# A change to a kernel

A Trainium2 kernel in raw Bass. Each change is traced through the code before it is run; then its result is given, and at the end why.

## The inputs

From the reference program:

~~~python
D_MODEL = 1024
BATCH = 1
SEQ = 256
DEPTH = 2
GRID_W = 64
N_META = 16
HEAD_DIM = 64
N_Q_HEADS = D_MODEL // HEAD_DIM
N_KV_HEADS = 4
GROUP = N_Q_HEADS // N_KV_HEADS
QKV_WIDTH = (N_Q_HEADS + 2 * N_KV_HEADS) * HEAD_DIM
Q_BLOCK = 128
ROPE_AXIS = HEAD_DIM // 2
ROPE_THETA = 10000.0
D_RNN = D_MODEL
N_RG_BLOCKS = 4
RG_BW = D_RNN // N_RG_BLOCKS
CONV_W = 4
CONV_LEFT = 2
RG_C = 8.0
D_FF = 2816
N_ATTN = (DEPTH + 1) // 2
N_REC = DEPTH // 2
NORM_EPS = 1e-6
kernel_name = "hybrid_gqa_rglru_macaron_encoder"
_drawn_inputs = setup_inputs
def setup_inputs(seed: int = 0) -> dict:
    key = jax.random.key(seed)
    ks = jax.random.split(key, 20)
    nrm = lambda k, shape, fan_in: jax.random.normal(k, shape, jnp.float32) * (fan_in ** -0.5)
    a0 = jax.random.uniform(ks[14], (N_REC, 2, D_RNN), jnp.float32, 0.9, 0.999)
    return {
        "x": jax.random.normal(ks[0], (BATCH, SEQ, D_MODEL), jnp.float32),
        "meta_tokens": jax.random.normal(ks[1], (N_META, D_MODEL), jnp.float32),
        "norm_gains": 1.0 + 0.05 * jax.random.normal(ks[2], (DEPTH, 6, D_MODEL), jnp.float32),
        "ffn_w_in": nrm(ks[3], (DEPTH, 2, D_MODEL, 2 * D_FF), D_MODEL),
        "ffn_w_out": nrm(ks[4], (DEPTH, 2, D_FF, D_MODEL), D_FF),
        "attn_w_qkv": nrm(ks[5], (N_ATTN, D_MODEL, QKV_WIDTH), D_MODEL),
        "attn_q_gain": 1.0 + 0.05 * jax.random.normal(ks[6], (N_ATTN, HEAD_DIM), jnp.float32),
        "attn_k_gain": 1.0 + 0.05 * jax.random.normal(ks[7], (N_ATTN, HEAD_DIM), jnp.float32),
        "attn_w_o": nrm(ks[8], (N_ATTN, N_Q_HEADS * HEAD_DIM, D_MODEL), N_Q_HEADS * HEAD_DIM),
        "rec_w_in": nrm(ks[9], (N_REC, D_MODEL, 2 * D_RNN), D_MODEL),
        "rec_conv_w": nrm(ks[10], (N_REC, CONV_W, D_RNN), CONV_W),
        "rec_conv_b": 0.01 * jax.random.normal(ks[11], (N_REC, D_RNN), jnp.float32),
        "rec_gate_w": nrm(ks[12], (N_REC, 2, 2, N_RG_BLOCKS, RG_BW, RG_BW), RG_BW),
        "rec_gate_b": 0.01 * jax.random.normal(ks[13], (N_REC, 2, 2, D_RNN), jnp.float32),
        "rec_lambda": jnp.log(a0) - jnp.log1p(-a0),
        "rec_w_out": nrm(ks[15], (N_REC, D_RNN, D_MODEL), D_RNN),
    }
def setup_inputs(seed=0):
    import zlib
    import numpy as np
    out = dict(_drawn_inputs(seed))
    spreads = {}
    factors = {'rec_conv_b': 4.296, 'rec_gate_b': 34.252}
    for name, (base, spread) in spreads.items():
        noise = np.random.default_rng([zlib.crc32(name.encode()), seed]).standard_normal(out[name].shape)
        drawn = base * np.exp(spread * noise) if base else spread * noise
        out[name] = __import__('jax').numpy.asarray(drawn.astype(out[name].dtype))
    for name, factor in factors.items():
        out[name] = (out[name] * factor).astype(out[name].dtype)
    return out
~~~

## The kernel

This version passes the check below. Parts that the changes do not touch are left out, as marked.

~~~python
from contextlib import ExitStack
import numpy as np
import concourse.bass as bass
from concourse import mybir
ALU = mybir.AluOpType
ACT = mybir.ActivationFunctionType
F32 = mybir.dt.float32
F32R = mybir.dt.float32r
AX_X = mybir.AxisListType.X
P = 128
D = 1024
KC = D // P
SEQ = 256
META = 16
L = SEQ + META
FF = 2816
FC = FF // P
HD = 64
NKV = 4
GROUP = 4
QT_N = D // P
KT_N = NKV * HD // P
QKT = KT_N + QT_N
# ... lines 24 to 29 left out
WEIGHT_SLOTS = 4
UNIT_TILES = 16
OUT_K = (6, 6, 5, 5)
TOK = [(0, P), (P, P), (2 * P, L - 2 * P)]
KT = 96
KTOK = [0, KT, L - KT]
OVERLAP = 2 * KT - KTOK[2]
FFN_IN_UNITS = FC
FFN_OUT_UNITS = 4 * len(OUT_K)
FFN_UNITS = FFN_IN_UNITS + FFN_OUT_UNITS
U_QKV = FFN_UNITS
U_WO = U_QKV + 6
U_FFN = [0, U_WO + 4, U_WO + 4 + FFN_UNITS, 0]
# ... lines 43 to 45 left out
U_FFN[3] = U_ROUT + 4
# ... lines 47 to 64 left out
    plan, last = [], {0: 0, 1: 0, 2: 0}
# ... lines 66 to 113 left out
def build(nc, x, meta, gains, ffn_in, ffn_out, w_qkv, q_gain, k_gain, w_o, rec_in, conv_w, conv_b,
          gate_w, gate_b, lam, rec_out, consts, out):
    ctx = ExitStack()
    with ctx:
# ... lines 118 to 122 left out
        with nc.sbuf_tensor("rout_x", [P, 2, KC * L], F32) as rout_x:
            pass
        xh, xl = sb("xh", [P, KC, L], F32R), sb("xl", [P, KC, L], F32R)
        raw = sb("raw", [P, WEIGHT_SLOTS, UNIT_TILES * P])
        with nc.sbuf_tensor("rout_w", [P, 2, WEIGHT_SLOTS, UNIT_TILES * P], F32) as rout_w:
            pass
        wh = sb("wh", [P, WEIGHT_SLOTS, UNIT_TILES * P], F32R)
        wl = sb("wl", [P, WEIGHT_SLOTS, UNIT_TILES * P], F32R)
# ... lines 131 to 142 left out
        rc_pre = sb("rc_pre", [KT, 3])
# ... lines 144 to 155 left out
        qg = sb("qg", [P, 2])
# ... lines 157 to 160 left out
        with nc.sbuf_tensor("ah", [P, FC, L], F32R) as ah, nc.sbuf_tensor("al", [P, FC, L], F32R) as al:
            pass
        with nc.sbuf_tensor("tok_in", [P, 3, D], F32) as tok_in, nc.sbuf_tensor("vrow", [96, 2, P], F32) as vrow:
            pass
        with nc.sbuf_tensor("qt", [P, QT_N, L], F32) as qt, nc.sbuf_tensor("kd", [P, NKV, L], F32) as kd, \
                nc.sbuf_tensor("vt", [KT, 3, NKV * HD], F32) as vt, nc.sbuf_tensor("pt", [KT, 2, 3, GROUP, L], F32) as pt:
            pass
        with nc.sbuf_tensor("xc", [P, NB, 2, L], F32) as xc, nc.sbuf_tensor("gr", [P, BLOCKS_HELD, 2, 2, L], F32) as gr, \
                nc.sbuf_tensor("gi", [P, BLOCKS_HELD, 2, 2, L], F32) as gi, nc.sbuf_tensor("gw", [P, BLOCKS_HELD, 2, 2, L], F32) as gw:
# ... lines 170 to 172 left out
                nc.psum_tensor("weighed", [P, 512], F32) as weighed, nc.psum_tensor("score_even", [P, 2, 512], F32) as score_even:
            pass
# ... lines 175 to 181 stand in the diff
        head_mean_w = cst[:, C_BONES:C_BONES + 2]
        mean_w = cst[:, C_ONES:C_ONES + 1]
        cos = cst[:, C_COS:C_COS + L]
        sin = cst[:, C_SIN:C_SIN + L]
        qp, qs, qn, qc = tmp[:, 0:2, :], tmp[:, 2:4, :], tmp[:, 4:6, :], tmp[:, 6:8, :]
        gp, sl, up, aa = qp, qs, qn, qc
# ... lines 188 to 196 left out
        wh_ready, w_ready, out_unit_used = sem("wh_ready"), sem("w_ready"), sem("out_unit_used")
# ... lines 198 to 206 left out
        qk_done, q_squared, q_gained, q_sum, q_step, q_root, q_rot, q_cos, q_sin, q_roped, q_spread, q_final = (sem(n) for n in (
            "qk_done", "q_squared", "q_gained", "q_sum", "q_step", "q_root", "q_rot", "q_cos", "q_sin", "q_roped", "q_spread", "q_final"))
        v_done, rsq_ready, v_ready, k_dup = (sem(n) for n in ("v_done", "rsq_ready", "v_ready", "k_dup"))
# ... lines 210 to 222 left out
        norm_q_sum, norm_q_root, norm_q_ready, shift_ready = (sem(n) for n in ("norm_q_sum", "norm_q_root", "norm_q_ready", "shift_ready"))
# ... lines 224 to 232 left out
        def slot(u):
            return u % WEIGHT_SLOTS
# ... lines 235 to 241 left out
        X_OF_FFN = (0, 2, 3, 5)
# ... lines 243 to 258 left out
        def _(sp):
# ... lines 260 to 264 left out
            def ffn(n):
                u0 = U_FFN[n]
# ... lines 267 to 288 left out
            def last_out(vout):
                sp.wait_ge(pv_done, 2 * NKV)
                sp.wait_ge(xr_done, KC)
                sp.dma_start(last_gain, gains[1, 5:6, :].broadcast_to([P, D])).then_inc(s_gain, 16)
                for half in range(2):
                    for j, kn in enumerate(LAST_K):
                        u = U_LAST + len(LAST_K) * half + j
                        sp.wait_ge(w_ready, u - WEIGHT_SLOTS + 1)
                        dst = raw[:, slot(u), 0:kn * 512].rearrange("p (k c) -> p k c", k=kn)
                        sp.dma_start(dst, vout[:, 4 * j:4 * j + kn, 512 * half:512 * half + 512]).then_inc(landed[slot(u)], 16)
            def vectors():
# ... lines 300 to 303 left out
                for row, gain in ((V_QG, q_gain), (V_KG, k_gain)):
                    sp.dma_start(vrow[row:row + 1, 1, :].rearrange("a (n p) -> a n p", n=2),
                                 gain.rearrange("(a b p) -> a b p", a=1, b=1).broadcast_to([1, 2, HD])).then_inc(s_vec, 16)
                sp.dma_start(cst[:, C_ROT:C_N], consts[:, C_ROT:C_N]).then_inc(s_rope, 16)
            sp.dma_start(tok_in[0:L - 2 * P, 2, :], x[2 * P - META:SEQ, :]).then_inc(s_xin, 16)
            sp.dma_start(tok_in[META:P, 0, :], x[0:P - META, :]).then_inc(s_xin, 16)
# ... lines 310 to 316 stand in the diff
                load(U_WO + j, 0, KC, v[:, :, 256 * j:256 * j + 256])
            ffn(1)
            ffn(2)
            v = rec_in.rearrange("(k p) c -> p k c", p=P)
            for j, what in enumerate(REC_ORDER):
# ... lines 322 to 324 left out
                else:
                    sp.wait_ge(w_ready, u - WEIGHT_SLOTS + 1)
                if what[0] == "g":
                    dst = raw[:, slot(u), :].rearrange("p (g k c) -> p g k c", g=4, k=2)
                    for g in range(4):
                        sp.dma_start(dst[:, g], gate_w[g // 2, g % 2, n].rearrange("(k p) c -> p k c", p=P)).then_inc(landed[slot(u)], 16)
                else:
                    c0 = (D if what[0] == "x" else 0) + 256 * n
                    dst = raw[:, slot(u), :].rearrange("p (k c) -> p k c", k=KC)
                    sp.dma_start(dst, v[:, :, c0:c0 + 256]).then_inc(landed[slot(u)], 16)
# ... lines 335 to 338 left out
            def next_input(j, col):
                u = U_FFN[3] + j
                sp.dma_start(raw[:, slot(u), :].rearrange("p (k c) -> p k c", k=KC), vin[:, :, col:col + 256]).then_inc(landed[slot(u)], 16)
# ... lines 342 to 346 left out
            sp.wait_ge(w_ready, U_REC + REC_ORDER.index("e2") + 1)
# ... lines 348 to 350 left out
            sp.wait_ge(w_ready, U_REC + REC_ORDER.index("e3") + 1)
# ... lines 352 to 356 left out
            for t in range(2):
                for half in range(2):
                    cols = slice(D // 2 * half, D // 2 * (half + 1))
# ... lines 360 to 363 left out
        def _(pe):
            def product(dst, u, tile, mh, ml, first, last):
                a = wh[:, slot(u), tile * P:(tile + 1) * P]
                b = wl[:, slot(u), tile * P:(tile + 1) * P]
                pe.matmul(dst, b, mh, start=first, stop=False)
                pe.matmul(dst, a, ml, start=False, stop=False)
                return pe.matmul(dst, a, mh, start=False, stop=last)
# ... lines 371 to 387 stand in the diff
                if done is not None and k == KC - 1:
                    for product_done in last:
                        product_done.then_inc(done, 1)
                return last
            def first_tiles(tiles):
                for k in range(KC):
                    if k % 4 == 0:
                        pe.wait_ge(w_ready if k else w_half, 1)
                    pe.wait_ge(xh_ready, k + 1)
                    for dst, u, m in tiles:
                        a, b = (v[:, slot(u), (2 * k + m) * P:(2 * k + m + 1) * P] for v in (wh, wl))
                        pe.matmul(dst, b, xh[:, k, :], start=k == 0, stop=False)
# ... lines 400 to 411 left out
            def mean_of_h(n):
                pe.wait_ge(hacc_step, 8 * n + 8)
                for c, a in enumerate(KTOK):
                    last = pe.matmul(SUM_PRE[0:KT, SC + c:SC + c + 1], hacc[:, a:a + KT], mean_w, start=True, stop=True)
                last.then_inc(pre_sum, 1)
            def spread_r(n):
                pe.wait_ge(rc_ready, n + 1)
                spread(SUM_PRE, rc_pre).then_inc(r_spread, 1)
            def ffn(n):
                u0, f0, x0, t0, pj = U_FFN[n], n * FC, X_OF_FFN[n] * KC, FFN_T0[n], X_OF_FFN[n]
                tiles = [[(bank[ffn_banks(m)[part]][:, t0:L], u0 + part, m) for m in range(2)] for part in range(2)]
                if n == 0:
                    first_tiles(tiles[0])
                for step in ([tiles[0] + tiles[1]] if n else tiles[1:]):
                    for k in range(KC):
                        if k == 0 and n == 0:
                            pe.wait_ge(w_half, 2)
                        elif k == (0 if n else 4):
                            pe.wait_ge(w_ready, step[-1][1] + 1)
# ... lines 431 to 437 stand in the diff
                def mtile(u, it, m, banks, f, before):
                    if before is not None:
                        pe.wait_ge(up_scaled, before + 1 + WEIGHT_SLOTS * it)
                    for part in range(2):
                        if m == 0:
                            pe.wait_ge(w_ready, u + 1 + part + WEIGHT_SLOTS * it)
# ... lines 444 to 450 stand in the diff
                    for j in range(2):
                        m = 2 * p + j
                        before = {2: None, 3: f0, 4: f0 + 1}.get(m, f0 + m - 2)
                        mtile(u0 + 2 * p, it, j, ffn_banks(m), f0 + m, before)
# ... lines 455 to 473 left out
                def group(g, it, banks, check):
                    k0 = 0
                    for j, kn in enumerate(OUT_K):
                        pe.wait_ge(w_ready, v0 + 4 * g + j + 1 + WEIGHT_SLOTS * it)
                        for m in range(2):
                            if check and j == 0:
                                pe.wait_ge(mg_ready, 8 * pj + 2 * g + m - 1 + 2 * it)
                            for k in range(kn):
                                if g == 0 and m == 0:
                                    pe.wait_ge(a_ready, f0 + k0 + k + 1)
# ... lines 484 to 535 left out
            def last_out(f0):
                def rows(half, t, j, k):
                    f, u = 4 * j + k, U_LAST + len(LAST_K) * half + j
                    if half == 0 and t == 0:
                        pe.wait_ge(a_ready, f0 + f + 1)
# ... lines 541 to 547 left out
                for half in range(2):
                    for j in range(n - 1 - half):
                        pe.wait_ge(w_ready, U_LAST + n * half + j + 1)
# ... lines 551 to 554 left out
                    pe.wait_ge(w_ready, U_LAST + n * half + n)
# ... lines 556 to 558 left out
                                last = rows(half, t, j, k)
                        last.then_inc(y_done, 1)
# ... lines 561 to 572 stand in the diff
                    dst = SUM_PRE[:, SC + 3:SC + 8]
                    for half in range(2):
                        pe.matmul(dst[:, 2 * half:2 * half + 2], hacc[:, P * half:P * half + P], mean_w.broadcast_to([P, 2]), start=True, stop=True)
                    for g in range(GROUP):
                        last = pe.matmul(dst[32 * g:32 * g + 32, 4:5], hacc[:, L - 32:L], mean_w, start=True, stop=True)
                    last.then_inc(norm_q_sum, 1)
                def head_means(t):
                    pe.wait_ge(q_squared, t + 1)
                    if t:
                        pe.wait_ge(q_step, 3 * t - 2)
                    if t < KT_N:
                        for c, a in enumerate(KTOK):
                            last = pe.matmul(QSUM[0:KT, 2 * c:2 * c + 2], qs[:, t % 2, a:a + KT], head_mean_w, start=True, stop=True)
                    else:
                        for half in range(2):
                            pe.matmul(QSUM[:, 2 * half:2 * half + 2], qs[:, t % 2, P * half:P * half + P], head_mean_w, start=True, stop=True)
                        for e in range(2):
                            o = HD * (t % 2) + 32 * e
                            last = pe.matmul(QSUM[o:o + 32, 4:5], qs[:, t % 2, L - 32:L], head_mean_w[:, e:e + 1], start=True, stop=True)
                    last.then_inc(q_sum, 1)
                def rotate(t):
                    pe.wait_ge(q_gained, t + 1)
                    if t:
                        pe.wait_ge(q_sin, t)
                    pe.matmul(ROTB[:, 0:L // 2], rotm, qp[:, t % 2, 0:L // 2], start=True, stop=True)
                    pe.matmul(ROTB[:, L // 2:L], rotm, qp[:, t % 2, L // 2:L], start=True, stop=True).then_inc(q_rot, 1)
                def spread_scale(t):
                    pe.wait_ge(q_step, 3 * t + 3)
                    if t:
                        pe.wait_ge(q_final, t)
                    spread(QSCALE, hs[:, t].rearrange("p c g -> p (c g)"), 2).then_inc(q_spread, 1)
                def scores(s):
                    j, q = divmod(s, STEPS_S)
                    if s >= 2:
                        pe.wait_ge(p_exp, first_tile(s - 1))
                    dst = SCORE[s % 2]
                    if q == 0:
                        pe.wait_ge(q_roped, KT_N + 2 * j + 2)
                        for g in range(GROUP):
                            o = HD * (g % 2)
                            last = pe.matmul(dst[32 * g:32 * g + 32, 0, 0:L], qt[o:o + HD, 2 * j + g // 2, L - 32:L],
                                             kd[o:o + HD, j, :], start=True, stop=True)
                    else:
                        j, i, half = pair_of(s)
                        for keys in (slice(0, L // 2), slice(L // 2, L)):
                            for e in range(2):
                                o = HD * e
                                last = pe.matmul(dst[:, e, keys], qt[o:o + HD, 2 * j + i, P * half:P * half + P],
                                                 kd[o:o + HD, j, keys], start=True, stop=True)
                    last.then_inc(s_done, 1)
                def turn(s):
                    for i, (e, b, placed) in enumerate(TURN[s]):
# ... lines 625 to 627 left out
                        for c, k0 in enumerate(KTOK):
                            last = pe.transpose(flipped[0:KT, b, P * c:P * c + P], prow[:, 2 * (s % 2) + e, k0:k0 + KT], ident)
                        last.then_inc(t_done, 1)
                def weigh(s):
# ... lines 632 to 635 left out
                    cols = slice(P, L) if half else slice(0, P)
                    for c in range(3):
                        for e in range(2):
                            last = pe.matmul(weighed[HD * e:HD * e + HD, cols], vt[:, c, HD * j:HD * j + HD],
                                             pt[:, j % 2, c, 2 * i + e, cols], start=c == 0, stop=c == 2, skip_group_check=True)
# ... lines 641 to 689 stand in the diff
                weigh(STEPS - 1)
            def begin_wo(k0, k1):
                pe.wait_ge(w_ready, U_WO + 1)
                if k0 == 0:
                    pe.wait_ge(p_exp, first_tile(STEPS - 1))
                for k in range(k0, k1):
                    pe.wait_ge(o_ready, k + 1)
                    for m in range(2):
                        product(bank[PROJ_BANKS[1][0][m]][:, 0:L], U_WO, 2 * k + m, xh[:, k, :], xl[:, k, :], k == 0, False)
            def exact(dst, w, x, first, last):
                n = x.shape[-1] // 2
                for half in range(2):
                    cols = slice(half * n, half * n + n)
                    done = pe.matmul(dst[:, cols], w, x[:, cols], start=first and half == 0, stop=last, skip_group_check=True)
                return done
            def recurrent():
                t0 = PROJ_T0[4]
                banks_read = {"x3": (xr_scaled, 4), "e0": (xr_scaled, 6), "e1": (xr_scaled, 8), "e2": (e_scaled, 2), "e3": (e_scaled, 4)}
                pe.wait_ge(w_ready, U_REC + 2)
# ... lines 709 to 714 left out
                for j, what in enumerate(REC_ORDER[2:], 2):
                    n, u = int(what[1]), U_REC + j
                    if what[0] == "g":
                        if n == 0:
                            keep_warm(4, bank[6])
                        pe.wait_ge(landed[slot(u)], landed_at[u])
# ... lines 721 to 784 left out
        def _(act):
            def high(u, it, kn=KC, freed=None, units=1):
                act.wait_ge(landed[slot(u)], landed_at[u] + 16 * it)
                if freed is not None:
                    act.wait_ge(*freed)
                act.activation(wh[:, slot(u), 0:kn * 256], raw[:, slot(u), 0:kn * 256], ACT.Copy).then_inc(wh_ready, units)
# ... lines 791 to 833 left out
            def ffn(n, after):
                u0, f0, t0, pj = U_FFN[n], n * FC, FFN_T0[n], X_OF_FFN[n]
# ... lines 836 to 905 left out
            def copy_h(i):
                t, half = divmod(i, 2)
                act.wait_ge(h_turned, i + 1)
                act.activation(h_tok[:, t, 512 * half:512 * half + 512], bank[6][:, :], ACT.Copy).then_inc(h_turned_copied, 1)
            def last_out():
# ... lines 911 to 913 left out
                def squares(half, t):
# ... lines 915 to 917 left out
                    act.activation(junk, last_bank(half, t)[:, :], ACT.Square, accum_out=ysq[:, t, half:half + 1]).then_inc(y_squared, 1)
# ... lines 919 to 923 left out
                for t in range(2):
# ... lines 925 to 927 left out
                    act.activation(yrt[:, t, 1:2], ysq[:, t, 1:2], ACT.Sqrt, scale=4.0 / D, bias=yrt[:, t, 0:1]).then_inc(y_root, 1)
            def projection(pj, u0):
                for g in range(4):
                    square_tile(pj, 2 * g, PROJ_BANKS[pj][g][0])
                    square_tile(pj, 2 * g + 1, PROJ_BANKS[pj][g][1])
                    if g < 3:
                        high(u0 + g + 4, 0)
                root_of_projection(pj)
            def attention():
                def squared(t):
# ... lines 938 to 949 stand in the diff
                        v = hs[:, t].rearrange("p c g -> p (c g)")
                    else:
                        a, n = factor_columns(t)
                        v = hq[:, a:a + n]
                    act.activation(v, v, ACT.Sqrt, bias=EPS).then_inc(q_root, 1)
# ... lines 955 to 974 stand in the diff
                    if s >= 2:
                        act.wait_ge(t_done, first_tile(s - 1))
                    for e, a in enumerate(range(first_tile(s), first_tile(s + 1))):
                        act.activation(prow[:, 2 * (s % 2) + e, :], SCORE[s % 2][:, e, 0:L], ACT.Exp,
                                       scale=hq[:, factor_column(a):factor_column(a) + 1], bias=shift[:, a:a + 1],
                                       accum_out=rsum[:, a:a + 1]).then_inc(p_exp, 1)
                def place(s):
                    j, q = divmod(s, STEPS_S)
                    act.wait_ge(t_done, first_tile(s + 1))
                    if q == 0:
                        if j >= 2:
                            act.wait_ge(pv_done, 2 * j - 2)
                        src = flipped[0:KT, TURN[s][0][1], 0:3 * P].rearrange("p (c g q) -> p c g q", c=3, g=GROUP)[:, :, :, 16:32]
                        act.activation(pt[:, j % 2, :, :, 2 * P:L], src, ACT.Copy).then_inc(pt_ready, 1)
                    else:
                        j, i, half = pair_of(s)
                        b0, b1 = sorted(b for e, b, placed in TURN[s])
                        src = flipped[0:KT, b0:b1 + 1, 0:3 * P].rearrange("p g (c q) -> p g c q", c=3)
                        dst = pt[:, j % 2, :, 2 * i:2 * i + 2, P * half:P * half + P].rearrange("p c g q -> p g c q")
                        act.activation(dst, src, ACT.Copy).then_inc(pt_ready, 1)
                exponents(0)
# ... lines 996 to 1001 stand in the diff
            def recurrent():
                def unit_high(what, freed, units):
                    high(U_REC + REC_ORDER.index(what), 0, KC, freed, units)
# ... lines 1005 to 1013 left out
                def tangents(n):
# ... lines 1015 to 1017 left out
                    for d in range(2):
                        for i in range(2):
                            act.activation(gw[:, n % BLOCKS_HELD, d, i, :], gr[:, n % BLOCKS_HELD, d, i, :], ACT.Tanh,
                                           scale=c4[:, d, 2 * n + i:2 * n + i + 1]).then_inc(tanh_done, 1)
                def exponents(n):
                    act.wait_ge(tanh_done, 4 * n + 4)
                    for d in range(2):
                        for i in range(2):
                            v = gr[:, n % BLOCKS_HELD, d, i, :]
                            act.activation(v, v, ACT.Exp, scale=c8[:, d, 2 * n + i:2 * n + i + 1]).then_inc(exp_done, 1)
                def input_scale(n):
                    for d in range(2):
                        act.wait_ge(rec_step, 4 * n + 2 * d + 2)
                        v = gw[:, n % BLOCKS_HELD, d]
                        act.activation(v, v, ACT.Sqrt, scale=-1.0).then_inc(root_done, 1)
# ... lines 1033 to 1071 left out
            def recurrent_out():
                t0 = PROJ_T0[4]
                for m in range(KC):
# ... lines 1075 to 1077 left out
                    act.activation(sqb[:, m % 2, t0:L], rout_dst(m), ACT.Square).then_inc(sq_ready, 1)
                    act.activation(mg[:, m, t0:L], rout_dst(m), ACT.Copy, scale=vec_a[:, g:g + 1]).then_inc(mg_ready, 1)
# ... lines 1080 to 1087 left out
            def high_half(u, i):
                act.wait_ge(landed[slot(u)], landed_at[u])
                cols = slice(i * KC * P, (i + 1) * KC * P)
                act.activation(wh[:, slot(u), cols], raw[:, slot(u), cols], ACT.Copy).then_inc(wh_ready if i else wh_half, 1)
# ... lines 1092 to 1099 left out
            high_half(1, 0)
            high_half(1, 1)
# ... lines 1102 to 1110 stand in the diff
            attention()
            projection(1, U_WO)
            make_x(2)
            high(U_WO + 3 + 4, 0)
            ffn(1, True)
            make_x(3)
            high(U_FFN[1] + FFN_UNITS + 3, 0)
# ... lines 1118 to 1125 left out
        def _(dve):
            def low(u, it, kn=KC, units=1):
                dve.wait_ge(wh_ready, u + 1 + WEIGHT_SLOTS * it)
                w = raw[:, slot(u), 0:kn * 256]
                dve.tensor_tensor(wl[:, slot(u), 0:kn * 256], w, wh[:, slot(u), 0:kn * 256].bitcast(F32), ALU.subtract).then_inc(w_ready, units)
            def low_x(n, c):
# ... lines 1132 to 1134 left out
                dve.scalar_tensor_tensor(xl[:, c, t0:L], h[:, c, t0:L], vec_a[:, g:g + 1], xh[:, c, t0:L].bitcast(F32),
                                         ALU.mult, ALU.subtract).then_inc(x_ready, 1)
            def rc_of_h(n):
# ... lines 1138 to 1144 stand in the diff
            def add_squares(pj, m, it=0):
                t0 = PROJ_T0[pj]
# ... lines 1147 to 1149 left out
            def clear_sum():
                dve.memset(acc[:, :], 0.0).then_inc(acc_step, 2)
            def residual(pj):
# ... lines 1153 to 1157 left out
                def scale(c):
# ... lines 1159 to 1162 left out
                for c in range(KC):
                    scale(c)
                    add(c)
                    if c >= 1:
                        low_x(n, c - 1)
# ... lines 1168 to 1173 stand in the diff
                    dve.tensor_copy(vec_b[:, :], bank[6][:, 0:VB]).then_inc(vec_ready, 1)
                def scaled(m, it=0):
                    banks = ffn_banks(m)
                    b = m % 2
                    dve.wait_ge(gu_done, f0 + m + 1 + 4 * it)
                    if f0 + m >= 2:
                        dve.wait_ge(silu_done, f0 + m - 1 + 4 * it)
                    dve.tensor_tensor(gp[:, b, t0:L], bank[banks[0]][:, t0:L], r[:, t0:L], ALU.mult).then_inc(gate_scaled, 1)
                    dve.tensor_tensor(up[:, b, t0:L], bank[banks[1]][:, t0:L], r[:, t0:L], ALU.mult).then_inc(up_scaled, 1)
                def hidden(m, it=0):
                    b = m % 2
                    dve.wait_ge(silu_done, f0 + m + 1 + 4 * it)
                    dve.wait_ge(up_scaled, f0 + m + 1 + 4 * it)
                    if f0 + m >= 2:
                        dve.wait_ge(ah_ready, f0 + m - 1 + 4 * it)
                    dve.tensor_tensor(aa[:, b, t0:L], sl[:, b, t0:L], up[:, b, t0:L], ALU.mult).then_inc(a_full, 1)
                def tile_low(m, it=0):
                    b = m % 2
                    dve.wait_ge(ah_ready, f0 + m + 1 + 4 * it)
# ... lines 1193 to 1276 left out
            def attention():
                def head_root_in(t):
                    dve.wait_ge(q_sum, t + 1)
                    if t < KT_N:
                        dve.tensor_tensor(hs[:, t], QSUM[0:KT, 0:6].rearrange("p (c g) -> p c g", g=2),
                                          rsq[:, :].rearrange("p (c o) -> p c o", o=1).broadcast_to([KT, 3, 2]), ALU.mult).then_inc(q_step, 1)
                    else:
                        a, n = factor_columns(t)
                        dve.tensor_tensor(hq[:, a:a + n], QSUM[:, 0:n], rsq_q[:, 0:n], ALU.mult).then_inc(q_step, 1)
                def head_factor(t):
                    dve.wait_ge(q_root, t + 1)
                    if t < KT_N:
                        dve.reciprocal(hs[:, t], hs[:, t]).then_inc(q_step, 1)
                        dve.wait_ge(q_step, 3 * t + 2)
                        dve.tensor_tensor(hs[:, t], hs[:, t], rc_pre[:, :].rearrange("p (c o) -> p c o", o=1).broadcast_to([KT, 3, 2]),
                                          ALU.mult).then_inc(q_step, 1)
                    else:
                        a, n = factor_columns(t)
                        dve.reciprocal(hq[:, a:a + n], hq[:, a:a + n]).then_inc(q_step, 1)
                        dve.wait_ge(q_step, 3 * t + 2)
                        dve.tensor_tensor(hq[:, a:a + n], hq[:, a:a + n], rc_q[:, 0:n], ALU.mult).then_inc(q_step, 1)
                def times_sin(t):
                    dve.wait_ge(q_rot, t + 1)
                    if t >= 2:
                        dve.wait_ge(q_roped, t - 1)
                    dve.tensor_tensor(pad[:, t % 2, 0:L], ROTB[:, 0:L], sin, ALU.mult).then_inc(q_sin, 1)
                def final(t):
                    dve.wait_ge(q_roped, t + 1)
                    dve.wait_ge(q_spread, t + 1)
                    dve.tensor_tensor(kd[:, 2 * t, :], qn[:, t, :], QSCALE[:, 0:L], ALU.mult)
                    dve.tensor_tensor(kd[:, 2 * t + 1, :], qn[:, t, :], QSCALE[:, 0:L], ALU.mult).then_inc(q_final, 1)
# ... lines 1308 to 1341 stand in the diff
                    dve.tensor_reduce(nmax[:, a:a + n], SCORE[s % 2][:, 0:n, 0:L], AX_X, ALU.max, negate=True).then_inc(nmax_ready, 1)
                def shifted(s):
# ... lines 1344 to 1356 left out
                def out_split(pair):
                    dve.wait_ge(pv_done, pair + 1)
                    dve.tensor_copy(xh[:, pair, :], weighed[:, 0:L]).then_inc(oh_ready, 1)
                    dve.wait_ge(oh_ready, pair + 1)
                    dve.tensor_tensor(xl[:, pair, :], weighed[:, 0:L], xh[:, pair, :].bitcast(F32), ALU.subtract).then_inc(o_ready, 1)
                maximum(0)
                shifted(0)
                head_root_in(QKT - 1)
                times_sin(QKT - 1)
# ... lines 1366 to 1373 stand in the diff
                            out_split(2 * j + i)
                    if s + 2 < STEPS:
                        maximum(s + 2)
                        shifted(s + 2)
                out_split(2 * NKV - 1)
                low(U_WO + 3, 0)
            def recurrent():
# ... lines 1381 to 1416 left out
                def scans(n):
                    for d in range(2):
# ... lines 1419 to 1422 left out
                        for i in range(2):
                            a_, b_, o_ = (v[:, n % BLOCKS_HELD, d, i, :] for v in (gr, gi, gw))
# ... lines 1425 to 1430 stand in the diff
                unit_low("x3", 2)
                x_scaled(1)
# ... lines 1433 to 1456 left out
                s, t = slice(2 * last, 2 * last + 2), slice(PROJ_T0[4], L)
# ... lines 1458 to 1462 left out
                low(U_FFN[3], 0, KC, 5)
                low(U_FFN[3] + 1, 0)
            def recurrent_out():
                for m in range(6):
# ... lines 1467 to 1473 stand in the diff
                    steps[0] += 1
                    ins.then_inc(lam_v, 1)
# ... lines 1476 to 1495 left out
            def low_half(u, i):
# ... lines 1497 to 1499 left out
                last.then_inc(w_ready if i else w_half, 1)
            def copy_h(c):
                dve.wait_ge(x_trans, c + 1)
                dve.tensor_copy(h[:, c, :], bank[4 + c % 4][:, 0:L]).then_inc(h_ready, 1)
            copy_h(0)
            dve.wait_ge(vecs_t, 1)
            dve.tensor_copy(vec_a[:, :], bank[3][:, 0:96]).then_inc(vec_ready, 1)
# ... lines 1507 to 1517 left out
            dve.tensor_scalar(vec_h[:, :], vec_a[:, :], 0.5, None, ALU.mult).then_inc(vec_ready, 1)
# ... lines 1519 to 1539 stand in the diff
            def sum_squares(n):
                t0 = PROJ_T0[n - 1] if n else 0
# ... lines 1542 to 1552 left out
            def rotary():
                def times_cos(t):
                    pool.wait_ge(q_gained, t + 1)
                    if t >= 2:
                        pool.wait_ge(q_roped, t - 1)
                    pool.tensor_tensor(qc[:, t % 2, :], qp[:, t % 2, :], cos, ALU.mult).then_inc(q_cos, 1)
# ... lines 1559 to 1564 left out
                for t in range(QKT):
                    times_cos(t)
                    if t == KT_N + 3:
                        pool.wait_ge(q_final, KT_N)
                        pool.dma_start(kd[HD:P, 0:NKV:2, :], kd[0:HD, 0:NKV:2, :]).then_inc(k_dup, 16)
                        pool.dma_start(kd[0:HD, 1:NKV:2, :], kd[HD:P, 1:NKV:2, :]).then_inc(k_dup, 16)
# ... lines 1571 to 1623 left out
~~~

## The check

Each version is built for the chip and then run in the instruction-level simulator with its race detector on. The run must end, and the outputs must be finite and agree with the reference within bounds. A version can fail by a data race, a semaphore race, a deadlock, NaN or inf, wrong values, a read of memory that it has not written, or a refusal by the build. The simulator fills memory that was never written with NaN and refuses most reads of bytes that still belong to an earlier tile. The race detector takes semaphore waits and drains, with what follows from them, as order. Queue order serves between TensorE's matmuls and transposes, except in the row-tile case below; on another engine it does not order a compute instruction's write after an earlier compute instruction's read, whatever the distance. It also counts as data races, when nothing orders them, two engines on one PSUM bank and 32-partition quadrant, reads included; two matmuls from different row tiles of one tiling mode into one bank and quadrant; and two Pool instructions in which different Q7 cores both read or both write the same 16 partitions, the cores being counted from each operand's start partition. A wait on an engine's compute instruction covers its earlier compute instructions. Most reads of SBUF or PSUM bytes last written under another tensor's name are refused, padding included.

## Change 1, to the kernel above

~~~diff
--- before.py
+++ after.py
@@ -175,7 +175,12 @@
         bank = [ctx.enter_context(nc.psum_tensor(f"bank{i}", [P, 512], F32)) for i in range(8)]
         SUM_POST, SUM_PRE = bank[6], bank[7]
         SC = 384
-        QSUM, ROTB, QSCALE = bank[5], bank[3], bank[4]
+        QSUM, ROTB, QSCALE = bank[5], bank[3], bank[6]
+        U_VAL = U_QKV + 5
+        def qk_bank(t):
+            return {2: bank[2], 3: bank[4]}.get(t, bank[t % 2])
+        def value_part(c):
+            return bank[4][0:KT, 0:256] if c == 2 else bank[2][0:KT, 256 * c:256 * c + 256]
         SCORE = (score_even, score_odd)
         ident = cst[:, C_ID:C_ID + P]
         rotm = cst[:, C_ROT:C_ROT + P]
@@ -310,7 +315,7 @@
             sp.dma_start(tok_in[:, 1, :], x[P - META:2 * P - META, :]).then_inc(s_xin, 16)
             ffn(0)
             v = w_qkv.rearrange("(k p) c -> p k c", p=P)
-            for j, c0 in enumerate((1024, 1280, 0, 256, 512, 768)):
+            for j, c0 in enumerate((1024, 0, 256, 512, 768, 1280)):
                 load(U_QKV + j, 0, KC, v[:, :, c0:c0 + 256])
             v = w_o.rearrange("(k p) c -> p k c", p=P)
             for j in range(4):
@@ -371,17 +376,12 @@
             def keep_warm(products, dst):
                 for _ in range(products):
                     pe.matmul(dst[:, 0:P], ident, ident, start=True, stop=True)
-            def chunk(tiles, k, norm, t0, values=None, done=None):
+            def chunk(tiles, k, norm, t0, done=None):
                 pe.wait_ge(xh_ready, KC * norm + k + 1)
                 for dst, u, tile in tiles:
                     a, b = (v[:, slot(u), tile * P:(tile + 1) * P] for v in (wh, wl))
                     pe.matmul(dst, b, xh[:, k, t0:L], start=k == 0, stop=False)
                     pe.matmul(dst, a, xh[:, k, t0:L], start=False, stop=False)
-                if values is not None:
-                    x, wv_h, wv_l, parts = values
-                    for dst, a in parts:
-                        pe.matmul(dst, x[:, k, a:a + KT], wv_l, start=k == 0, stop=False)
-                        pe.matmul(dst, x[:, k, a:a + KT], wv_h, start=False, stop=False)
                 pe.wait_ge(x_ready, KC * norm + k + 1)
                 last = [pe.matmul(dst, wh[:, slot(u), tile * P:(tile + 1) * P], xl[:, k, t0:L], start=False, stop=k == KC - 1)
                         for dst, u, tile in tiles]
@@ -431,7 +431,8 @@
                         last = chunk([(dst, u, 2 * k + m) for dst, u, m in step], k, X_OF_FFN[n], t0)
                 for m in range(2):
                     last[-2 + m].then_inc(gu_done, 1)
-                mean_of_h(X_OF_FFN[n])
+                if n:
+                    mean_of_h(X_OF_FFN[n])
                 if n == 0:
                     pe.wait_ge(s_vec, 16 * 6)
                     pe.transpose(bank[6][:, 0:VB], vrow[0:VB, 1, :], ident[0:VB, 0:VB]).then_inc(vecs_t, 1)
@@ -444,7 +445,9 @@
                         for k in range(KC):
                             last = product(bank[banks[part]][:, t0:L], u + part, 2 * k + m,
                                            xh[:, k, t0:L], xl[:, k, t0:L], k == 0, k == KC - 1)
-                            if f == f0 + 2 and part == 0 and k == 3:
+                            if n == 0 and f == f0 + 2 and part == 0 and k == 7:
+                                mean_of_h(0)
+                            if f == f0 + 2 and (part, k) == ((0, 3) if n else (1, 6)):
                                 spread_r(X_OF_FFN[n])
                     last.then_inc(gu_done, 1)
                 def pair(p, it):
@@ -561,12 +564,7 @@
             def attention():
                 pe.wait_ge(w_ready, U_QKV + 2)
                 for k in range(KC):
-                    values = [(bank[2 + c][0:KT, 0:NKV * HD], a) for c, a in enumerate(KTOK)]
-                    wv_h, wv_l = (v[:, slot(U_QKV + 1), k * 256:(k + 1) * 256] for v in (wh, wl))
-                    chunk([(bank[m][:, 0:L], U_QKV, 2 * k + m) for m in range(KT_N)], k, 1, 0, (xh, wv_h, wv_l, values), qk_done)
-                    for dst, a in values:
-                        last = pe.matmul(dst, xl[:, k, a:a + KT], wv_h, start=False, stop=k == KC - 1)
-                last.then_inc(v_done, 1)
+                    chunk([(qk_bank(t)[:, 0:L], U_QKV + t // 2, 2 * k + t % 2) for t in range(4)], k, 1, 0, qk_done)
                 mean_of_h(1)
                 def norm_for_queries():
                     pe.wait_ge(pre_root, 2)
@@ -641,49 +639,72 @@
                     if half:
                         last.then_inc(pv_done, 1)
                 pe.wait_ge(s_rope, 16)
-                for t in range(KT_N, QKT):
+                def mean_and_rotation(t):
+                    head_means(t)
+                    rotate(t)
+                def values(c, k):
+                    dst, x = value_part(c), slice(KTOK[c], KTOK[c] + KT)
+                    wv_h, wv_l = (v[:, slot(U_VAL), k * 256:(k + 1) * 256] for v in (wh, wl))
+                    pe.matmul(dst, xh[:, k, x], wv_l, start=k == 0 and c != 1, stop=False, skip_group_check=True)
+                    pe.matmul(dst, xh[:, k, x], wv_h, start=False, stop=False, skip_group_check=True)
+                    return pe.matmul(dst, xl[:, k, x], wv_h, start=False, stop=k == KC - 1, skip_group_check=True)
+                for t in range(4, QKT):
                     if t % 2 == 0:
-                        pe.wait_ge(w_ready, U_QKV + 2 + (t - KT_N) // 2 + 1)
-                    pe.wait_ge(q_gained, t - 1)
+                        pe.wait_ge(w_ready, U_QKV + t // 2 + 1)
+                    pe.wait_ge(q_gained, t - 3 if t < 6 else t - 1)
                     for k in range(KC):
-                        last = product(bank[t % 2][:, 0:L], U_QKV + 2 + (t - KT_N) // 2, 2 * k + t % 2,
+                        last = product(qk_bank(t)[:, 0:L], U_QKV + t // 2, 2 * k + t % 2,
                                        xh[:, k, :], xl[:, k, :], k == 0, k == KC - 1)
                         if k == KC - 1:
                             last.then_inc(qk_done, 1)
-                        if (t, k) == (KT_N, 3):
-                            norm_for_queries()
-                        if (t, k) == (KT_N, 5):
-                            head_means(0)
-                            pe.wait_ge(v_ready, 3)
-                            rotate(0)
-                        if (t, k) == (KT_N, 7):
-                            head_means(1)
-                        if (t, k) == (KT_N + 1, 0):
-                            rotate(1)
-                        if (t, k) == (KT_N + 1, 3):
-                            spread_scale(0)
-                        if (t, k) == (KT_N + 1, 7):
-                            spread_scale(1)
-                        if t > KT_N and k == (5 if t == KT_N + 1 else 3):
-                            head_means(t - 1)
-                            rotate(t - 1)
-                        if t == QKT - 1 and k == 5:
+                        if t == 4:
+                            if k == 3:
+                                mean_and_rotation(0)
+                            if k == 5:
+                                norm_for_queries()
+                            if k == 7:
+                                mean_and_rotation(1)
+                        if t == 5:
+                            if k == 2:
+                                spread_scale(0)
+                            if k == 3:
+                                mean_and_rotation(2)
+                            if k == 6:
+                                spread_scale(1)
+                            if k == 7:
+                                mean_and_rotation(3)
+                        if t == 6:
+                            if k == 2:
+                                mean_and_rotation(4)
+                            if k == 6:
+                                mean_and_rotation(5)
+                        if t > 6 and k == 3:
+                            mean_and_rotation(t - 1)
+                        if t == QKT - 1 and k == 6:
                             pe.wait_ge(k_dup, 32)
                             scores(0)
-                head_means(QKT - 1)
-                rotate(QKT - 1)
-                pe.wait_ge(q_gained, QKT)
-                scores(1)
-                pe.wait_ge(v_ready, 4)
+                pe.wait_ge(w_ready, U_VAL + 1)
+                for c in range(3):
+                    for k in range(KC):
+                        last = values(c, k)
+                        if (c, k) == (0, 4):
+                            mean_and_rotation(QKT - 1)
+                        if (c, k) == (0, 7):
+                            pe.wait_ge(q_gained, QKT)
+                            scores(1)
+                    last.then_inc(v_done, 1)
                 for s in range(STEPS):
                     if s + 2 < STEPS:
                         scores(s + 2)
                     if s == 0:
                         pe.wait_ge(q_step, 3 * QKT - 2)
                         pe.wait_ge(q_sin, QKT)
+                        pe.wait_ge(v_ready, 2)
                     if s >= STEPS - 2:
                         begin_wo(3 * (s - STEPS + 2), 3 * (s - STEPS + 2) + 3)
                     turn(s)
+                    if s == 0:
+                        pe.wait_ge(v_ready, 4)
                     if s >= 1 and (s - 1) % STEPS_S:
                         weigh(s - 1)
                 begin_wo(6, 7)
@@ -938,12 +959,12 @@
                     act.wait_ge(qk_done, t + 1)
                     if t >= 2:
                         act.wait_ge(q_sum, t - 1)
-                    act.activation(qs[:, t % 2, :], bank[t % 2][:, 0:L], ACT.Square).then_inc(q_squared, 1)
+                    act.activation(qs[:, t % 2, :], qk_bank(t)[:, 0:L], ACT.Square).then_inc(q_squared, 1)
                     if t >= 2:
                         act.wait_ge(q_rot, t - 1)
                         act.wait_ge(q_cos, t - 1)
                     g = 1 if t < KT_N else 0
-                    act.activation(qp[:, t % 2, :], bank[t % 2][:, 0:L], ACT.Copy, scale=qg[:, g:g + 1]).then_inc(q_gained, 1)
+                    act.activation(qp[:, t % 2, :], qk_bank(t)[:, 0:L], ACT.Copy, scale=qg[:, g:g + 1]).then_inc(q_gained, 1)
                 def root(t):
                     act.wait_ge(q_step, 3 * t + 1)
                     if t < KT_N:
@@ -955,20 +976,30 @@
                 squared(0)
                 squared(1)
                 root_of_h(1)
-                act.wait_ge(v_done, 1)
-                high(U_QKV + 4, 0)
+                high(U_QKV + 4, 0, KC, (qk_done, 4))
                 act.wait_ge(norm_q_sum, 1)
                 act.activation(rc_q[:, :], SUM_PRE[:, SC + 3:SC + 8], ACT.Sqrt, bias=EPS).then_inc(norm_q_root, 1)
                 root(0)
+                squared(2)
                 root(1)
-                squared(KT_N)
-                high(U_QKV + 5, 0)
-                for t in range(KT_N + 1, QKT):
-                    root(t - 1)
-                    squared(t)
-                    if t % 2 and t < QKT - 1:
-                        high(U_QKV + 2 + (t - KT_N) // 2 + 4, 0)
-                root(QKT - 1)
+                squared(3)
+                high(U_QKV + 5, 0, KC, (qk_done, 4))
+                root(2)
+                squared(4)
+                root(3)
+                squared(5)
+                high(U_WO, 0, KC, (qk_done, 6))
+                root(4)
+                squared(6)
+                root(5)
+                root(6)
+                squared(7)
+                high(U_WO + 1, 0, KC, (qk_done, 8))
+                root(7)
+                squared(8)
+                root(8)
+                squared(9)
+                root(9)
                 load_table(ACT.Exp)
                 def exponents(s):
                     act.wait_ge(shift_ready, s + 1)
@@ -996,6 +1027,8 @@
                 for s in range(STEPS):
                     if s + 1 < STEPS:
                         exponents(s + 1)
+                    if s == 0:
+                        high(U_WO + 2, 0, KC, (qk_done, 10))
                     place(s)
                 high(U_WO + 3, 0)
                 load_table(ACT.Sqrt)
@@ -1102,9 +1135,9 @@
             h_square(0, 0)
             h_square(0, 1)
             high(2, 0)
+            high(3, 0)
             for c in range(2, KC):
                 h_square(0, c)
-            high(3, 0)
             ffn(0, True)
             make_x(1)
             high(U_FFN[0] + FFN_UNITS + 3, 0)
@@ -1138,7 +1171,6 @@
                 dve.wait_ge(pre_root, n + 1)
                 dve.reciprocal(rc_pre[:, :], rc_pre[:, :]).then_inc(rc_ready, 1)
             def r_of_h(n):
-                rc_of_h(n)
                 dve.wait_ge(r_spread, n + 1 if n == 0 else n)
                 dve.tensor_copy(r[:, :], SUM_PRE[:, 0:L]).then_inc(r_ready, 1)
                 dve.wait_ge(r_ready, n + 1 if n == 0 else n)
@@ -1168,6 +1200,10 @@
                 low_x(n, KC - 1)
             def ffn(n, after):
                 u0, f0, t0, pj = U_FFN[n], n * FC, FFN_T0[n], X_OF_FFN[n]
+                rc_of_h(X_OF_FFN[n])
+                if n:
+                    low(u0 + 3, 0)
+                    clear_sum()
                 r_of_h(X_OF_FFN[n])
                 if n == 0:
                     dve.wait_ge(vecs_t, 2)
@@ -1308,34 +1344,30 @@
                 rc_of_h(1)
                 dve.wait_ge(rc_ready, 2)
                 dve.tensor_tensor(rsq[:, :], rc_pre[:, :], rc_pre[:, :], ALU.mult).then_inc(rsq_ready, 1)
-                dve.wait_ge(v_done, 1)
-                for c in range(3):
-                    dve.tensor_scalar(vt[:, c, :], bank[2 + c][0:KT, 0:NKV * HD], rc_pre[:, c:c + 1], None, ALU.mult).then_inc(v_ready, 1)
-                dve.wait_ge(v_ready, 3)
-                dve.memset(vt[0:OVERLAP, 2, :], 0.0).then_inc(v_ready, 1)
+                low(U_QKV + 3, 0)
                 dve.wait_ge(norm_q_root, 1)
                 dve.reciprocal(rc_q[:, :], rc_q[:, :]).then_inc(norm_q_ready, 1)
                 dve.wait_ge(norm_q_ready, 1)
                 dve.tensor_tensor(rsq_q[:, :], rc_q[:, :], rc_q[:, :], ALU.mult).then_inc(norm_q_ready, 1)
                 dve.wait_ge(rsq_ready, 1)
-                for t in range(KT_N):
+                dve.wait_ge(norm_q_ready, 2)
+                for t in range(QKT - 1):
                     head_root_in(t)
                     times_sin(t)
                     head_factor(t)
-                final(0)
-                dve.wait_ge(norm_q_ready, 2)
-                for t in range(KT_N, QKT - 1):
-                    head_root_in(t)
-                    times_sin(t)
-                    head_factor(t)
-                    if t < KT_N + 4:
-                        low(U_QKV + 4 + t - KT_N, 0)
-                    if t == KT_N:
+                    if t == 1:
+                        final(0)
+                    if t == 2:
                         final(1)
-                    if t == KT_N + 4:
-                        clear_sum()
-                    if t == QKT - 3:
-                        low(U_WO + 2, 0)
+                    if t == 3:
+                        low(U_QKV + 4, 0)
+                    if t == 5:
+                        low(U_QKV + 5, 0)
+                    if t in (6, 7):
+                        low(U_WO + t - 6, 0)
+                def value(c):
+                    dve.wait_ge(v_done, c + 1)
+                    dve.tensor_scalar(vt[:, c, :], value_part(c), rc_pre[:, c:c + 1], None, ALU.mult).then_inc(v_ready, 1)
                 def maximum(s):
                     a, n = first_tile(s), first_tile(s + 1) - first_tile(s)
                     dve.wait_ge(s_done, s + 1)
@@ -1366,8 +1398,17 @@
                 head_factor(QKT - 1)
                 maximum(1)
                 shifted(1)
+                value(0)
+                value(1)
                 for s in range(STEPS):
                     normalise(s)
+                    if s == 0:
+                        value(2)
+                        dve.wait_ge(v_ready, 3)
+                        dve.memset(vt[0:OVERLAP, 2, :], 0.0).then_inc(v_ready, 1)
+                    if s == 10:
+                        low(U_WO + 2, 0)
+                        clear_sum()
                     if s >= 2 and (s - 2) % STEPS_S:
                         j, i, half = pair_of(s - 2)
                         if half:
@@ -1425,6 +1466,7 @@
                             if d:
                                 a_, b_, o_ = a_[:, ::-1], b_[:, ::-1], o_[:, ::-1]
                             dve.tensor_tensor_scan(o_, a_, b_, 0.0, ALU.mult, ALU.add).then_inc(scan_done, 1)
+                rc_of_h(4)
                 r_of_h(4)
                 x_scaled(0)
                 conv(0)
@@ -1467,7 +1509,6 @@
                     add_squares(4, m)
                 residual(4)
                 low(U_FFN[3] + 2, 0)
-                low(U_FFN[3] + 3, 0)
             def softplus():
                 steps = [0]
                 def link(ins):
@@ -1519,21 +1560,15 @@
             low(2, 0)
             low(3, 0)
             ffn(0, True)
-            low(U_FFN[0] + FFN_UNITS + 3, 0)
             attention()
             projection(1, U_WO)
-            low(U_WO + 3 + 4, 0)
-            clear_sum()
             ffn(1, True)
-            low(U_FFN[1] + FFN_UNITS + 3, 0)
-            clear_sum()
             ffn(2, True)
             clear_sum()
             dve.memset(pad[:, :, 0:CONVL], 0.0).then_inc(pad_zero, 1)
             dve.memset(pad[:, :, CONVL + L:], 0.0).then_inc(pad_zero, 1)
             recurrent()
             recurrent_out()
-            clear_sum()
             ffn(3, False)
         @block.gpsimd
         def _(pool):
~~~

### Trace

1. The hunks, in order.
   - QSCALE moves from bank[4] to bank[6]. `qk_bank` gives t=2 bank[2], t=3 bank[4], the rest bank[t%2]. `value_part` puts c=0 and c=1 in the two halves of bank[2], and c=2 in bank[4].
   - SP reorders the QKV units: K, four Q, then V as unit 5.
   - PE: `chunk` loses its values part.
   - PE ffn(0): `mean_of_h(0)` and `spread_r` move later.
   - PE attention: four tiles in the chunk, values after tile 9, new interleaving, waits on v_ready 2 and 4.
   - ACT: squares read `qk_bank(t)`; the `high` calls carry `qk_done` waits; `high(3, 0)` comes earlier.
   - DVE: `rc_of_h` leaves `r_of_h`; `low(u0 + 3)` and `clear_sum` move into ffn; the head loop is merged; `value(c)` replaces the vt block.

2. Weight units. Tile t uses `U_QKV + t // 2`: t=0,1 is K (1024), t=2..9 is Q (0 to 768), and V is U_QKV+5. Could a slot be rewritten too early?
   - U_QKV+4 replaces unit 0 and U_QKV+5 replaces unit 1, both behind qk_done 4.
   - U_WO replaces U_QKV+2 (t=4,5) behind qk_done 6. U_WO+1 replaces +3 behind 8. U_WO+2 replaces +4 behind 10.
   - U_WO+3 replaces V. Its `high` follows every `place`, whose t_done comes from turns issued after the values.

   Each `low` waits for its own wh_ready, so wl follows wh. Slots hold.

3. The moved lows and clears. Before, U_WO+7, U_FFN[1]+FFN_UNITS+3 and U_FFN[3]+3 were lowered ahead of ffn(1), (2) and (3). With `u0 + 3` these are the same units, in the same order. ffn(0)'s successor U_QKV+3 is lowered in attention. PE first needs it at t=6, through `w_ready, U_QKV + 4`, and DVE's `low(U_QKV + 3, 0)` precedes the head loop. The clears still number one per later ffn, one before the projection and one before recurrent. `rc_of_h` runs for 0, 1, 2, 3, 4, 5 once each. These counts agree.

4. ffn(0). Does the late `mean_of_h(0)` leave the vector transpose into bank[6] unordered after `copy_h(6)`? The tiles[1] chunk ends with `pe.wait_ge(x_ready, KC * norm + k + 1)` = 8, and x_ready follows h, which copy_h writes. That closes it. Could `spread_r` deadlock at m=2? It needs rc_ready 1, from pre_root, from the mean at part 0, k=7. Tile 2 has `before` None, so PE does not wait on up_scaled there. The w_ready u0+4 for part 1 comes from `low(3, 0)`, before ffn on DVE, and `high(3, 0)` now precedes the remaining squares.

5. The head pipeline, by hand.
   - t=4, k=3: head_means(0) needs q_squared 1. At k=5 comes the norm. At k=7, head_means(1) needs q_step 1, which DVE gives after norm_q_ready 2, itself after the k=5 sum and the ACT root. No cycle.
   - t=5: spread_scale(0) needs q_step 3. head_means(2) needs squared(2), which follows root(0), and q_step 4. spread_scale(1) needs q_step 6 and q_final 1; `final(0)` follows head_factor(1). head_means(3) needs q_step 7, after final(0).
   - t=6: q_gained 5 comes from squared(4), after root(2) (q_step 7). head_means(5) needs q_step 13, from head_root_in(4).
   - t=9, k=3: head_means(8) needs q_step 22 and q_squared 9, after root(7).
   - k=6: scores(0) waits k_dup 32, which follows q_final 2, so bank[6] has been read by both `final` calls.

   No deadlock appears in the printed waits.

6. Tile banks. t=4 rewrites bank[0] after q_gained 1, t=5 rewrites bank[1] after 2, and t=6 waits for 5, so tile 4 has been read. Banks 2 and 4 hold tiles 2 and 3. Values come after t=9's q_gained 8 wait, so ACT has finished with them. QSUM (bank 5) and ROTB (bank 3) overlap neither.

7. Accumulation in bank[2]. Is c=1 safe with `start=k==0 and c != 1`, so never a start? As the Trainium skill's PSUM page states, a first matmul clears the bits over the whole 2 KiB bank in the quadrants it writes. c=0, k=0 covers partitions 0 to 95, and so does c=1. Columns 256:512 then hold clear bits, so c=1's first product overwrites and later ones add. The arithmetic is sound.

8. Who reads bank[2], and when? PE:
   `for c in range(3): for k in range(KC): last = values(c, k) ... last.then_inc(v_done, 1)`
   v_done is 1 after c=0, k=7, then 2 and 3. No wait stands between c=0's last product and c=1's first. Those c=1 products write bank[2][0:96, 256:512].
   DVE: `dve.wait_ge(v_done, c + 1)`, then `tensor_scalar(vt[:, c, :], value_part(c), ...)`. For c=0 the wait is v_done 1 and the read is bank[2][0:96, 0:256].
   Columns differ, but 512 F32 columns fill one 2 KiB bank and both accesses span quadrants 0, 1 and 2.

9. Is value(0) held past c=1 by an earlier DVE wait? Before it come head_root_in(9) (q_sum 10, raised at (0,4)), head_factor(9) (q_root 10), and maximum(1) (s_done 2, raised by scores(1) at (0,7)). All rest on PE work no later than c=0. shifted's body is partly left out, but its visible purpose hangs on nmax and factors. The 24 products of c=1 therefore have no order against value(0). In the other direction, PE's first v_ready wait is in the s=0 turn block, after all values. The same PSUM page says accesses to one bank and quadrant by TensorE and VectorE collide even on disjoint columns, and the check counts that as a data race.

10. The rest. value(1) waits v_done 2, when only c=2 in bank[4] remains. value(2) waits 3. PE waits v_ready 2 before turn(0) and 4 before later turns. Which bank turn(0) uses is among lines left out. vt is fully written, the overlap rows zeroed after v_ready 3.

11. Forecast: the weight order, pipeline waits and accumulation bits should hold. The unordered pair is value(0)'s VectorE read of bank[2] against PE's c=1 writes to that bank and those quadrants. It does not depend on a rare schedule, because neither side waits for the other. A data race should be reported first.

Verdict before the run: it fails with a data race (chance of passing: 4 in 100).

### Result

The version failed with a data race.

~~~text
PsumBankConflict: PSUM bank conflict (core 0): DVE READ(bank2) and the earlier PE WRITE(bank2) both use PSUM bank 2, partitions 0-31, and nothing orders them: the earlier instruction is PE instruction #2034 and engine DVE is only synchronized with PE instructions through #2010.
Prior Instruction I-2250 :  PE Matmult out=[dt.float32@bank2_set+256:[[512, 96], [1, 256]]] in=[dt.float32r@wh_set+7936:[[8192, 128], [1, 256]], dt.float32r@xl_set+2000:[[2176, 128], [1, 96]]] start_tensor_calc=False stop_tensor_calc=True tile_size=(128, 128) tile_position=(0, 0)  update:S[v_done]++1
Current Instruction I-9528 : DVE TensorScalarPtr wait:S[v_done]>=1 out=[dt.float32@vt_set:[[768, 96], [1, 256]]] in=[dt.float32@bank2_set:[[512, 96], [1, 256]], dt.float32@rc_pre_set:[[3, 96], [1, 1]]] op0=AluOpType.mult reverse0=False op1=AluOpType.bypass reverse1=False apply_transpose=False is_tensor_scalar_addr=False is_scalar_tensor_tensor=False is_tensor_tensor_scan=False negate_second_output=False  update:S[v_ready]++1
~~~

## Trying a fix

Steps 8 and 9 found it. PE #2034 is the last product of c=1; DVE, held by `v_done>=1`, is synchronized only through #2010, 24 products earlier. Both halves share bank 2, so `value(0)` must wait for the second increment too; `value(2)` reads bank 4 alone.

~~~diff
--- before.py
+++ after.py
@@ -1367,5 +1367,5 @@
                         low(U_WO + t - 6, 0)
                 def value(c):
-                    dve.wait_ge(v_done, c + 1)
+                    dve.wait_ge(v_done, max(c + 1, 2))
                     dve.tensor_scalar(vt[:, c, :], value_part(c), rc_pre[:, c:c + 1], None, ALU.mult).then_inc(v_ready, 1)
                 def maximum(s):
~~~

With a wait for 2, `value(0)` and `value(1)` start after every value product in bank[2]; c=2 writes bank[4] and is still read at 3. No cycle arises, because PE reaches its first `v_ready` wait only after all three parts. The remaining risk lies in left-out lines: the bank `turn(0)` writes after `v_ready` 2, and faults that the first report hid. The counts traced elsewhere are unchanged, so a pass is likely. Chance of passing: 85 in 100.

The patched version passed the check.

The run confirms that holding `value(0)` to two increments closes the reported conflict, and no other fault showed; the patched version was not run on a chip. The patch cures the fault and gives up only the overlap of `value(0)` with c=1. #2010 is the last matmul of `scores(1)`, which DVE has waited for through `s_done` 2. The word "must" was too strong: a PE wait on `v_ready` 1 before c=1 would order the pair too.

## Why change 1 failed

The rule that decides the case is the check's count of two engines on one PSUM bank and quadrant, reads included. The Trainium skill's PSUM page gives it too, disjoint columns included, and says that a real overlap raises `PSUM_COLLISION` and mostly corrupts the reader, so a chip is exposed whenever the two coincide (not run). Before the change each value part had its own bank, and one `v_done` increment followed all the products.

The trace in hindsight. The forecast was right, for the real cause. Step 8 found the pair and step 9 decided it. One sentence of step 8 is false: between c=0's last product and c=1's first stand `pe.wait_ge(q_gained, QKT)` and `scores(1)`. That wait is for ACT's squared(9), not for value(0), so the finding stands. Step 9 had to judge `shifted`, which is partly left out. The message settles that doubt: DVE's knowledge of PE ends just before c=1's first product, so no unseen wait covered c=1. Step 10 left open the bank that turn(0) uses, and step 4 leaned on partly unprinted `low_x`; the patched version raised no complaint there in the simulator. The trace named no second fault.

To carry over. When a change packs several matmul outputs into one PSUM bank, check that each access by another engine is ordered against every matmul write into a quadrant of that bank that both touch, whatever the columns. Either the reader waits for the write, or the later write waits for the reader.
